# A change to a kernel

A Trainium2 kernel in raw Bass for eight cores. Each change is traced through the code before it is run; then its result is given, and at the end why.

## The inputs

From the reference program:

~~~python
D_MODEL = 1024
BATCH = 16
SEQ = 256
DEPTH = 2
DEC_BATCH = 8
DEC_SEQ = 2048
PAST_LEN = 256
GRID_W = 64
N_CONV_LAYERS = (DEPTH + 1) // 2
N_ATTN_LAYERS = DEPTH // 2
SC_WIDTH = D_MODEL // 2
SC_KERNEL = 3
CF_WIDTH = D_MODEL // 2
CF_KERNEL = 31
GQA_HEADS = 8
GQA_KV_HEADS = 2
GQA_HEAD_DIM = 64
MLA_HEADS = 8
MLA_Q_LORA = 384
MLA_KV_LORA = 256
MLA_NOPE = 64
MLA_ROPE = 32
MLA_V = 64
FFN_HIDDEN = ((8 * D_MODEL // 3 + 255) // 256) * 256
ROPE_THETA = 10000.0
NORM_EPS = 1e-6
Q_BLOCK = 128
N_MOD = 6
CONV_IN = 3 * SC_WIDTH + 2 * CF_WIDTH
CONV_MIX = SC_WIDTH + CF_WIDTH
GQA_Q = GQA_HEADS * GQA_HEAD_DIM
GQA_KV = GQA_KV_HEADS * GQA_HEAD_DIM
ATTN_IN = GQA_Q + 2 * GQA_KV + MLA_Q_LORA + MLA_KV_LORA + MLA_ROPE
ATTN_MIX = GQA_Q + MLA_HEADS * MLA_V
def setup_inputs(seed: int = 0) -> dict:
    key = jax.random.key(seed)
    ks = iter(jax.random.split(key, 40))
    f32 = jnp.float32
    def nrm(shape, scale=1.0):
        return jax.random.normal(next(ks), shape, f32) * scale
    def gain(shape):
        return 1.0 + nrm(shape, 0.05)
    na, nc = N_ATTN_LAYERS, N_CONV_LAYERS
    return {
        "x_prompt": nrm((BATCH, SEQ, D_MODEL)),
        "x_sample": nrm((DEC_BATCH, DEC_SEQ, D_MODEL)),
        "cache_gqa_k": nrm((DEC_BATCH, na, PAST_LEN, GQA_KV_HEADS, GQA_HEAD_DIM)),
        "cache_gqa_v": nrm((DEC_BATCH, na, PAST_LEN, GQA_KV_HEADS, GQA_HEAD_DIM)),
        "cache_mla_ckv": nrm((DEC_BATCH, na, PAST_LEN, MLA_KV_LORA)),
        "cache_mla_krope": nrm((DEC_BATCH, na, PAST_LEN, MLA_ROPE)),
        "c": nrm((DEC_BATCH, D_MODEL)),
        "c_ctx": nrm((D_MODEL,)),
        "ada_w": nrm((DEPTH, D_MODEL, N_MOD * D_MODEL), 0.5 * D_MODEL ** -0.5),
        "ada_b": nrm((DEPTH, N_MOD * D_MODEL), 0.02),
        "norm_pre": gain((DEPTH, 2, D_MODEL)),
        "norm_post": gain((DEPTH, 2, D_MODEL)),
        "conv_w_in": nrm((nc, D_MODEL, CONV_IN), D_MODEL ** -0.5),
        "conv_sc_w": nrm((nc, SC_KERNEL, SC_WIDTH), SC_KERNEL ** -0.5),
        "conv_cf_b_in": nrm((nc, 2 * CF_WIDTH), 0.02),
        "conv_cf_dw_w": nrm((nc, CF_KERNEL, CF_WIDTH), CF_KERNEL ** -0.5),
        "conv_cf_dw_b": nrm((nc, CF_WIDTH), 0.02),
        "conv_cf_ln_g": gain((nc, CF_WIDTH)),
        "conv_cf_ln_b": nrm((nc, CF_WIDTH), 0.02),
        "conv_w_out": nrm((nc, CONV_MIX, D_MODEL), CONV_MIX ** -0.5),
        "conv_b_out": nrm((nc, D_MODEL), 0.02),
        "attn_w_in": nrm((na, D_MODEL, ATTN_IN), D_MODEL ** -0.5),
        "attn_q_norm": gain((na, GQA_HEAD_DIM)),
        "attn_k_norm": gain((na, GQA_HEAD_DIM)),
        "attn_q_a_norm": gain((na, MLA_Q_LORA)),
        "attn_w_q_b": nrm((na, MLA_Q_LORA, MLA_HEADS * (MLA_NOPE + MLA_ROPE)), MLA_Q_LORA ** -0.5),
        "attn_kv_a_norm": gain((na, MLA_KV_LORA)),
        "attn_w_kv_b": nrm((na, MLA_KV_LORA, MLA_HEADS * (MLA_NOPE + MLA_V)), MLA_KV_LORA ** -0.5),
        "attn_w_out": nrm((na, ATTN_MIX, D_MODEL), ATTN_MIX ** -0.5),
        "ffn_w_gate": nrm((DEPTH, D_MODEL, FFN_HIDDEN), D_MODEL ** -0.5),
        "ffn_w_up": nrm((DEPTH, D_MODEL, FFN_HIDDEN), D_MODEL ** -0.5),
        "ffn_w_down": nrm((DEPTH, FFN_HIDDEN, D_MODEL), FFN_HIDDEN ** -0.5),
    }
~~~

## The kernel

This version passes the check below. Parts that the changes do not touch are left out, as marked.

~~~python
import numpy as np
import concourse.bass as bass
import concourse.mybir as mybir
from concourse.bass_utils import run_bass_kernel_spmd
F32 = mybir.dt.float32
BF16 = mybir.dt.bfloat16
AF = mybir.ActivationFunctionType
ALU = mybir.AluOpType
D = 1024
NS = 2048
NP_ = 512
NT = NS + NP_
FF = 2816
NHC = FF // 128
EPS = 1e-6
THETA = 10000.0
NK = 256 + NT
ARENA0 = 16512
ARENA1 = 229344
PADS31 = [15 + 512 * i for i in range(4)] + [2078, 2349]
PADS3 = [1 + 512 * i for i in range(4)] + [2050, 2307]
FFN_GROUPS = [[(0, 0, 512, 0), (512, 512, 512, 0), (2048, 1024, 256, 1)],
              [(1024, 0, 512, 0), (1536, 512, 512, 0), (2304, 1024, 256, 1)]]
ATT_BLOCKS = [(gt, gi, lt, n, v) for gi, g in enumerate(FFN_GROUPS) for (gt, lt, n, v) in g]
LAT_BLOCKS = [b for b in ATT_BLOCKS if b[4] == 0]
CTX_BLOCKS = [b for b in ATT_BLOCKS if b[4] == 1]
CONV_BLOCKS = LAT_BLOCKS + CTX_BLOCKS
SWAP16 = [(i + 16) % 32 for i in range(32)]
SWAP8 = [i + 8 if i % 16 < 8 else i - 8 for i in range(32)]
def _heads():
    for who in ("g", "m"):
        for p in range(4):
            for blk in LAT_BLOCKS[:2] + [None] + LAT_BLOCKS[2:]:
                for hh in range(2):
                    yield who, p, 2 * p + hh, blk
HEADS = list(_heads())
LAT_NO = {b[0]: i for i, b in enumerate(LAT_BLOCKS)}
UNITS = []
# ... lines 39 to 45 left out
LAST_UNIT = {_u[0]: _n for _n, _u in enumerate(UNITS)}
FIRST_UNIT = {_u[0]: _n for _n, _u in reversed(list(enumerate(UNITS)))}
PREP = {}
# ... lines 49 to 52 left out
COLS = {}
NCOL = 0
# ... lines 55 to 59 left out
def _rope_consts():
# ... lines 61 to 64 left out
    for half in (32, 16):
        C = np.zeros((128, NS), np.float64)
        S = np.zeros((128, NS), np.float64)
# ... lines 68 to 77 left out
class Sig:
    def __init__(self, nc, name, marks):
        self.h = nc.alloc_semaphore(name)
        self.name = name
        self.n = 0
        self.known = marks.get(name)
        self.mine = {}
    def inc(self, key, by=1):
        self.n += by
        self.mine[key] = self.n
        return self.h, by
    def at(self, key):
        return self.h, (0 if self.known is None else self.known[key])
class Banks:
    def __init__(self, ids, book, of):
        self.ids = ids
        self.i = 0
        self.book = book
        self.of = of
        self.free = []
    def take(self, key, sig, sig_key, width=1):
        at = self.i % len(self.ids)
        b = self.ids[at]
        self.i += width
        self.free = []
        for k in range(b, b + width):
            if k in self.book and self.book[k] not in self.free:
                self.free.append(self.book[k])
            self.book[k] = (sig, sig_key)
        self.of[key] = b
        return b
class Riders:
    def __init__(self):
        self.queue = ([], [])
        self.live = []
        self.since = [0, 0]
        self.need = [0, 0]
        self.done = [0, 0]
    def push(self, gen, gap, lane=0):
        self.queue[lane].append((gen, gap))
    def tick(self, times=1):
        for _ in range(times):
            for lane in range(2):
                if self.queue[lane] and self.since[lane] >= self.need[lane]:
                    gen, self.need[lane] = self.queue[lane].pop(0)
                    self.live.append((gen, lane))
                    self.since[lane] = 0
                self.since[lane] += 1
            for gen, lane in list(self.live):
                if next(gen, "end") == "end":
                    self.live.remove((gen, lane))
                    self.done[lane] += 1
    def drain(self, upto=None):
        while (self.queue[0] or self.queue[1] or self.live) if upto is None else self.done[0] < upto:
            self.tick()
def idle(ticks):
    for _ in range(ticks):
        yield
def build_pass(marks):
    nc = bass.Bass("TRN2", target_bir_lowering=False)
    def din(name, shape):
        return nc.dram_tensor(name, list(shape), F32, kind="ExternalInput").ap()
    def dout(name, shape):
        return nc.dram_tensor(name, list(shape), F32, kind="ExternalOutput").ap()
# ... lines 142 to 167 left out
    nk_d = dout("nk", [128, NP_])
    nv_d = dout("nv", [128, 4, 128])
    nckv_d = dout("nckv", [128, 2, NP_])
    nkr_d = dout("nkr", [32, NP_])
    x_scr = nc.dram_tensor("x_scr", [3, 128, 8 * NT], F32).ap()
    def x_block(t, gt, n):
        return t[:, 8 * gt:8 * (gt + n)].rearrange("p (c n) -> p c n", c=8)
# ... lines 175 to 177 left out
    def sb(name, shape, dt, at=None):
        n_sb[0] += 1
        n = (int(np.prod(shape[1:])) * size[dt] + 63) // 64 * 64
        o = off[0] if at is None else at
        if at is None:
            off[0] += n
        assert o + n <= ARENA1, (name, o + n)
        return nc.alloc_sbuf_tensor_at("%s_%d" % (name, n_sb[0]), list(shape), dt, offset=o)
# ... lines 186 to 202 left out
    tmpf = [sb("tmpf%d" % i, [128, 512], F32) for i in range(4)]
# ... lines 204 to 207 left out
    krf = sb("krf", [128, 512], F32, at=S0 + 4096)
    P0 = off[0]
    iot = sb("iot", [128, 128], F32, at=P0)
    HB = [sb("HB%d" % i, [128, 8, 1280], BF16, at=P0 + i * 20480) for i in range(2)]
# ... lines 212 to 231 left out
    QM = HB
    o += 2 * 20480
    QG = [sb("QG%d" % i, [128, 4, 1280], BF16, at=o + i * 10240) for i in range(2)]
    rk = [sb("rk%d" % j, [128, 512], F32, at=o + j * 2048) for j in range(4)]
    vout = sb("vout", [128, 4, 128], F32, at=o + 8192)
    kout = sb("kout", [128, NP_], F32, at=o + 10240)
    ckvo = sb("ckvo", [128, 2, NP_], F32, at=o + 12288)
    o += 2 * 10240
    KG = sb("KG", [128, 4, NK], BF16, at=o)
    oKG = [sb("oKG%d" % i, [128, 4, 1280], BF16, at=o + i * 10240) for i in range(2)]; o += 4 * NK * 2
    VG = sb("VG", [128, 22, 192], BF16, at=o)
    wout1 = sb("wout1", [128, 8, D], BF16, at=o - 4 * NK * 2 + 20480); o += 22 * 192 * 2
    ckvT = sb("ckvT", [128, 2, NK], BF16, at=o); o += 2 * NK * 2
    KM = [sb("KM%d" % i, [96, NK], BF16, at=o + i * NK * 2) for i in range(4)]
# ... lines 246 to 256 left out
    nsw = [sb("nsw%d" % i, [128, 512], F32, at=NSW0 + i * 2048) for i in range(2)]
    o = X0
    VM = [sb("VM%d" % i, [128, 22, 192], BF16, at=o + i * 8448) for i in range(2)]; o += 2 * 8448
# ... lines 260 to 265 left out
    def cat1(kc, grp, lt, n):
        return QG[grp][:, kc, lt:lt + n] if kc < 4 else QM[grp][:, 2 * (kc - 4), lt:lt + n]
    def o1(c, grp, lt, n):
        return QM[grp][:, 2 * c + 1, lt:lt + n] if c < 4 else oKG[grp][:, c - 4, lt:lt + n]
    psum = nc.alloc_psum_tensor("psum", [128, 8, 512], F32)
    ps = [psum[:, i, :] for i in range(8)]
    book, of = {}, {}
    bk = Banks(range(6), book, of)
# ... lines 274 to 280 left out
    def cv(name, i=0):
        return colv[:, COLS[name] + i:COLS[name] + i + 1]
    def A_(l, s, c, v):
        return Acoef[:, l, s, c, v:v + 1]
    def B_(l, s, c, v):
        return mod[:, l, 3 * s * 8 + c, v:v + 1]
    def G_(l, s, c, v):
        return Gcoef[:, l, s, c, v:v + 1]
    sigs = []
    def sig(name):
        s = Sig(nc, name, marks)
        sigs.append(s)
        return s
# ... lines 294 to 302 left out
    x_st = [sig("x_stored%d" % i) for i in range(2)]
# ... lines 304 to 306 left out
    nt = sig("norm_scaled")
# ... lines 308 to 341 left out
    km = sig("k_projected")
    ks = sig("k_stats_summed")
    ka = sig("k_act")
    kd = sig("k_dve")
# ... lines 346 to 348 left out
    o_st = sig("cache_out_stored")
# ... lines 350 to 355 left out
    qac = sig("q_act")
    qd = sig("q_dve")
# ... lines 358 to 369 left out
    jobs = [(("in", b[0]), None, (0, 0), b) for b in CONV_BLOCKS]
    for sub_layer, after in (((0, 0), (0, 1)), ((0, 1), (1, 0)), ((1, 0), (1, 1)), ((1, 1), None)):
# ... lines 372 to 374 left out
    GAP = {}
# ... lines 376 to 385 left out
    N_BEFORE = (6 + 6, 6 + 6 + 6 + 6)
    n_in = len(CONV_BLOCKS)
    def ada_slot(ng):
        return ng if ng < 8 else ng % 4
    def gap(no):
        return GAP[jobs[no][0]]
    def down_steps(l, gi):
        g = FFN_GROUPS[gi]
        if (l, gi) == (1, 1):
            return [(nch, [g[0], g[2]]) for nch in range(8)] + [(nch, [g[1]]) for nch in range(8)]
        return [(nch, g) for nch in range(8)]
    def norm_bank(no):
        if jobs[no][1] == (1, 1) and jobs[no][3][1]:
            return ba
        return bn1 if jobs[no][1] == (0, 0) and jobs[no][3][1] else bn
    def h_key(l, s, gt):
        return {(0, 0): "in", (0, 1): (0, 0), (1, 0): (0, 1), (1, 1): (1, 0)}[l, s], gt
    def out_pair(sub_layer, c, grp, lt, n):
        if sub_layer == (1, 0):
            if c < 4:
                return HB[grp][:, 2 * c + 1:2 * c + 4:2, lt:lt + n]
            return oKG[grp][:, c - 4:c - 2, lt:lt + n]
        return HB[grp][:, c:c + 2, lt:lt + n]
    def out_chunk(sub_layer, c, grp, lt, n):
        return o1(c, grp, lt, n) if sub_layer == (1, 0) else HB[grp][:, c, lt:lt + n]
# ... lines 411 to 415 left out
            def sums(part):
                bank = norm_bank(no)
                b = bank.take((key, part), nrs, (key, part, "ln"))
                for u in bank.free:
                    pe.wait_ge(*u[0].at(u[1]))
                for c in range(0, 8, 2):
                    pe.wait_ge(*nsq[part].at((key, c)))
                    buf = (nsqA, nsqB)[part][sq_i[part] % 4]
                    sq_i[part] += 1
                    for i in range(2):
                        m = pe.matmul(ps[b][:, :n], ones_b[:], buf[:, i, :n], start=(c + i == 0), stop=(c + i == 7))
                    m.then_inc(*nsm.inc((key, part, c)))
# ... lines 428 to 535 left out
        for no in range(n_in):
            side.push(norm(no), gap(no))
        last = len(CONV_BLOCKS) - 1
        for bi, (gt, grp, lt, n, v) in enumerate(CONV_BLOCKS):
# ... lines 540 to 589 left out
        for bi in range(last + 1):
# ... lines 591 to 630 left out
        for bi, (gt, grp, lt, n, v) in enumerate(ATT_BLOCKS):
# ... lines 632 to 682 left out
        def latent_queries(bi):
            (gt, grp, lt, n, v) = ATT_BLOCKS[bi]
            pe.wait_ge(*qd.at(("qa", gt, 2)))
            if bi == 0:
                pe.wait_ge(*qb_ld.at("all"))
            for p in range(4):
                b = bq.take(("qn", gt, p), *((qac, ("qn", gt, p)) if p < 2 else (qd, ("qn", gt, p))))
                for u in bq.free:
                    pe.wait_ge(*u[0].at(u[1]))
                for kc in range(3):
                    i = pe.matmul(ps[b][:, :n], wqb[:, kc, p * 128:(p + 1) * 128], qab[bi % 2][:, kc, :n],
                                  start=(kc == 0), stop=(kc == 2))
                i.then_inc(*q2.inc(("qn", gt, p)))
            for c in range(2):
                b = bq.take(("qr", gt, c), qac, ("qr", gt, c))
                for u in bq.free:
                    pe.wait_ge(*u[0].at(u[1]))
                for kc in range(3):
                    i = pe.matmul(ps[b][:, :n], wqb[:, kc, 512 + c * 128:512 + (c + 1) * 128], qab[bi % 2][:, kc, :n],
                                  start=(kc == 0), stop=(kc == 2))
                i.then_inc(*q2.inc(("qr", gt, c)))
        pe.wait_ge(*qw_ld.at("all"))
        pe.wait_ge(*nrs.at((h_key(1, 0, 2304), 1, "ln")))
        for bi, (gt, grp, lt, n, v) in enumerate(ATT_BLOCKS):
            h = QM[grp]
            def project(key, w, c):
                for kc in range(8):
                    i = pe.matmul(ps[b][:, :n], w[:, kc, c * 128:(c + 1) * 128], h[:, kc, lt:lt + n], start=(kc == 0), stop=(kc == 7))
                i.then_inc(*qm.inc(key))
            def head_sums(c0):
                b = bq.take(("qst", gt, c0), qac, ("ln", gt, c0), 2)
                for u in bq.free:
                    pe.wait_ge(*u[0].at(u[1]))
                for c in (c0, c0 + 1):
                    pe.wait_ge(*qac.at(("sq", gt, c)))
                    pe.matmul(ps[b + c - c0][:, :n], blk64_b[:], sqb[0][:, c, :n], start=True, stop=True).then_inc(*qs.inc((gt, c)))
# ... lines 719 to 808 left out
    def early_norms(side, norm, last_norm):
        for no in range(len(jobs) - 3, len(jobs) - 1):
            side.push(norm(no), gap(no))
        side.push(last_norm(), 0, 1)
    def first_job(l, gi):
        return N_BEFORE[l] + 3 * gi
    def act_prog(act):
# ... lines 816 to 818 left out
        def squares(no, part, c, src):
            key, n = jobs[no][0], jobs[no][3][3]
            h = hist[part]
            if len(h) >= 4:
                act.wait_ge(*nsm.at(h[-4]))
            act.activation((nsqA, nsqB)[part][len(h) % 4][:, :, :n], src, AF.Square).then_inc(*nsq[part].inc((key, c)))
            h.append((key, part, c))
        def norm(no):
            key, sub_layer, after, (gt, grp, lt, n, v) = jobs[no]
            def rstd(part):
                act.wait_ge(*nsm.at((key, part, 6)))
                if no and jobs[no - 1][1 + part] is not None:
                    act.wait_ge(*(nx, nt)[part].at((jobs[no - 1][0], 7)))
                r = nrsb[part][:, :n]
                act.activation(r, ps[bn.of[(key, part)]][:, :n], AF.Ln, bias=epsc[:, 0:1], scale=1.0 / D).then_inc(*nrs.inc((key, part, "ln")))
                act.wait_ge(*nrs.at((key, part, "ln")))
                act.activation(r, r, AF.Exp, scale=-0.5).then_inc(*nrs.inc((key, part, "exp")))
# ... lines 836 to 931 left out
        for no in range(n_in):
            side.push(norm(no), gap(no))
        last = len(CONV_BLOCKS) - 1
        for bi, (gt, grp, lt, n, v) in enumerate(CONV_BLOCKS):
# ... lines 936 to 981 left out
        for bi in range(len(CONV_BLOCKS)):
# ... lines 983 to 1005 left out
        for bi, (gt, grp, lt, n, v) in enumerate(ATT_BLOCKS):
# ... lines 1007 to 1041 left out
        def latent_queries(bi):
            (gt, grp, lt, n, v) = ATT_BLOCKS[bi]
            for p in range(2):
                act.wait_ge(*q2.at(("qn", gt, p)))
                for hh in range(2):
                    act.activation(QM[grp][0:64, 2 * p + hh, lt:lt + n], ps[bq.of[("qn", gt, p)]][64 * hh:64 * hh + 64, :n], AF.Copy
                                   ).then_inc(*qac.inc(("qn", gt, p)))
            for c in range(2):
                if bi:
                    act.wait_ge(*qd.at(("rp", ATT_BLOCKS[bi - 1][0], c)))
                    act.wait_ge(*qp.at(("r", ATT_BLOCKS[bi - 1][0], c)))
                act.wait_ge(*q2.at(("qr", gt, c)))
                act.activation(rpf[c][:, :n], ps[bq.of[("qr", gt, c)]][:, :n], AF.Copy).then_inc(*qac.inc(("qr", gt, c)))
        for bi, (gt, grp, lt, n, v) in enumerate(ATT_BLOCKS):
# ... lines 1056 to 1063 left out
            for c in range(4):
# ... lines 1065 to 1069 left out
                p = ps[bq.of[("q", gt, c)]][:, :n]
                act.activation(sqb[0][:, c, :n], p, AF.Square).then_inc(*qac.inc(("sq", gt, c)))
                act.activation(ntmp[c][:, :n], p, AF.Copy, scale=cv("qn")).then_inc(*qac.inc(("qf", gt, c)))
            def head_rstd(c0):
                act.wait_ge(*qs.at((gt, c0 + 1)))
                b = bq.of[("qst", gt, c0)]
                act.activation(qrs[:, c0:c0 + 2, :n], psum[:, b:b + 2, :n], AF.Ln, bias=epsc[:, 0:1], scale=1.0 / 64
                               ).then_inc(*qac.inc(("ln", gt, c0)))
                act.wait_ge(*qac.at(("ln", gt, c0)))
                act.activation(qrs[:, c0:c0 + 2, :n], qrs[:, c0:c0 + 2, :n], AF.Exp, scale=-0.5).then_inc(*qac.inc(("rs", gt, c0)))
            for c in range(3):
                act.wait_ge(*qm.at(("qa", gt, c)))
# ... lines 1082 to 1084 left out
                p = ps[bq.of[("qa", gt, c)]][:, :n]
                act.activation(sqb[1][:, c, :n], p, AF.Square).then_inc(*qac.inc(("sqa", gt, c)))
                act.activation(qaf[:, c, :n], p, AF.Copy).then_inc(*qac.inc(("qaf", gt, c)))
                if c == 0:
                    head_rstd(0)
# ... lines 1090 to 1093 left out
            act.activation(rsb[0][:, :n], ps[bq.of[("qast", gt)]][:, :n], AF.Ln, bias=epsc[:, 0:1], scale=1.0 / 384
                           ).then_inc(*qac.inc(("lna", gt)))
            act.wait_ge(*qac.at(("lna", gt)))
            act.activation(rsb[0][:, :n], rsb[0][:, :n], AF.Exp, scale=-0.5).then_inc(*qac.inc(("rsa", gt)))
        latent_queries(len(ATT_BLOCKS) - 1)
        act.wait_ge(*qd.at("all"))
        act.wait_ge(*o_st.at("all"))
        for u, (j, kc, (gt, grp, lt, n, v), first, last) in enumerate(UNITS):
            if u >= 4:
# ... lines 1103 to 1112 left out
    def dve_prog(dve):
# ... lines 1114 to 1116 left out
        def post(no, part):
# ... lines 1118 to 1121 left out
            for c in range(8):
# ... lines 1123 to 1126 left out
                dve.scalar_tensor_tensor(t, out_chunk((l, s), c, grp, lt, n), G_(l, s, c, v), nrsb[part][:, :n],
                                         ALU.mult, ALU.mult).then_inc(*ntp.inc((key, c)))
                dve.wait_ge(*ntp.at((key, c)))
                dve.tensor_tensor(x[:, c, :n], x[:, c, :n], t, ALU.add).then_inc(*nx.inc((key, c)))
                if c % 2:
                    yield
        def last_norm():
            yield from idle(20)
            yield from post(len(jobs) - 1, 1)
        def norm(no):
# ... lines 1137 to 1149 left out
            for c in range(8):
# ... lines 1151 to 1154 left out
                dve.scalar_tensor_tensor(t, x[:, c, :n], A_(l, s, c, v), nrsb[1][:, :n],
                                         ALU.mult, ALU.mult).then_inc(*nt.inc((key, c)))
                if c % 2:
                    yield
# ... lines 1159 to 1227 left out
        dve.wait_ge(*iota_ok.at(0))
        dve.tensor_scalar(ident_b[:], iot[:], 0.0, None, ALU.is_equal).then_inc(*const_ok.inc("all"))
        for ci in range(4):
            dve.memset(zpad[ci][:], 0.0).then_inc(*pad0.inc("z"))
        dve.wait_ge(*c_ld.at("all"))
        dve.wait_ge(*const_ok.at("all"))
        def taps(ci):
            for j in range(31):
                dve.tensor_scalar((dg, dgo)[ci % 2][:, j, :], ident_b[:], cv("dww", j * 4 + ci), None, ALU.mult
                                  ).then_inc(*dgs.inc(("dw", ci)))
# ... lines 1238 to 1240 left out
        dve.wait_ge(*pad0.at("z"))
        dve.wait_ge(*const_ok.at("all"))
        for no in range(n_in):
            side.push(norm(no), gap(no))
        last = len(CONV_BLOCKS) - 1
        for bi, (gt, grp, lt, n, v) in enumerate(CONV_BLOCKS):
            side.drain(bi + 1)
            for ci in range(4):
                side.tick()
                dve.wait_ge(*cact.at(("s", ci, bi)))
                dve.scalar_tensor_tensor(zpad[ci][:, PADS31[bi]:PADS31[bi] + n], ps[bk.of[("a", ci, bi)]][:, :n], cv("cfbin", ci),
                                         tmpf[ci][:, :n], ALU.add, ALU.mult).then_inc(*zg.inc((ci, bi)))
                side.tick()
            if bi == 0:
# ... lines 1255 to 1259 left out
        for ci in range(4):
# ... lines 1261 to 1266 left out
            elif ci == 2:
                for j in range(12):
                    dve.tensor_scalar(dg[:, j, :], ident_b[:], cv("scw", j % 3 * 4 + j // 3), None, ALU.mult).then_inc(*dgs.inc(("sc", j // 3)))
        side.drain()
        dve.wait_ge(*dwm.at((3, last)))
        dve.memset(ppad[:], 0.0).then_inc(*pad0.inc("p"))
        dve.wait_ge(*pad0.at("p"))
        def layer_norm(bi):
            (gt, grp, lt, n, v) = CONV_BLOCKS[bi]
            yield from idle(3)
            dve.wait_ge(*lna.at(("m", bi)))
            dve.tensor_tensor(nrsb[1][:, :n], rsb[0][:, :n], rsb[0][:, :n], ALU.mult).then_inc(*lnv.inc(("mm", bi)))
            yield
            dve.wait_ge(*lnv.at(("mm", bi)))
# ... lines 1281 to 1292 left out
            for ci in range(4):
                dve.wait_ge(*lnv.at(("sub", bi, ci)))
                dve.tensor_tensor(ntmp[ci][:, :n], ntmp[ci][:, :n], rsb[1][:, :n], ALU.mult).then_inc(*lnv.inc(("mul", bi, ci)))
            yield
            yield
        for bi in range(last + 1):
            side.push(layer_norm(bi), 4)
        for ci in range(4):
            if ci:
                dve.wait_ge(*scm.at((ci - 1, last)))
            for k in range(last + 3):
                if k <= last:
                    n = CONV_BLOCKS[k][3]
                    dve.wait_ge(*cin.at(("xa", ci, k)))
                    dve.wait_ge(*cact.at(("gc", ci, k)))
                    dve.tensor_tensor(ppad[:, PADS3[k]:PADS3[k] + n], ps[bk.of[("xa", ci, k)]][:, :n], tmpf[k % 2][:, :n],
                                      ALU.mult).then_inc(*pw.inc((ci, k)))
                if k >= 2:
                    bi = k - 2
                    (gt, grp, lt, n, v) = CONV_BLOCKS[bi]
                    dve.wait_ge(*scm.at((ci, bi)))
                    dve.wait_ge(*cact.at(("gb", ci, bi)))
                    dve.tensor_tensor(cat0[:, ci, gt:gt + n], ps[bk.of[("sc", ci, bi)]][:, :n], tmpf[2 + bi % 2][:, :n],
                                      ALU.mult).then_inc(*yaw.inc((ci, bi)))
                side.tick()
        side.drain()
        dve.wait_ge(*cin.at(("gb", 3, last)))
        wout(0, "cbout")
        ffn(0)
        for bi, (gt, grp, lt, n, v) in enumerate(ATT_BLOCKS):
            if bi == 3:
                side.drain()
            k0 = 256 + gt
            c0 = gt - NS
            side.tick(10)
            dve.wait_ge(*ka.at(("kf", gt)))
            if v == 0:
                dve.stream_shuffle(tmpf[1][:, :n], tmpf[0][:, :n], SWAP16).then_inc(*kd.inc(("ksh", gt)))
                dve.wait_ge(*rk_ld.at(gt))
                dve.wait_ge(*kd.at(("ksh", gt)))
                dve.tensor_tensor(tmpf[1][:, :n], tmpf[1][:, :n], rk[1][:, :n], ALU.mult).then_inc(*kd.inc(("kb", gt)))
                dve.wait_ge(*kp.at(("k", gt)))
                dve.wait_ge(*kd.at(("kb", gt)))
                dve.tensor_tensor(tmpf[1][:, :n], tmpf[1][:, :n], tmpf[2][:, :n], ALU.add).then_inc(*kd.inc(("kc", gt)))
                dve.wait_ge(*ka.at(("krf", gt)))
                dve.stream_shuffle(tmpf[3][64:96, :n], krf[64:96, :n], SWAP8).then_inc(*kd.inc(("rsh", gt)))
                dve.wait_ge(*kd.at(("rsh", gt)))
                dve.tensor_tensor(tmpf[3][64:96, :n], tmpf[3][64:96, :n], rk[3][64:96, :n], ALU.mult).then_inc(*kd.inc(("rb", gt)))
                dve.wait_ge(*kp.at(("r", gt)))
                dve.wait_ge(*kd.at(("rb", gt)))
                dve.tensor_tensor(KM[0][64:96, k0:k0 + n], tmpf[3][64:96, :n], krf[64:96, :n], ALU.add).then_inc(*kd.inc(("rdone", gt)))
                dve.wait_ge(*ka.at(("krs", gt)))
                dve.wait_ge(*kd.at(("kc", gt)))
                for g in range(2):
                    r0 = 64 * g
                    dve.tensor_tensor(KG[r0:r0 + 64, 3 * g, k0:k0 + n], tmpf[1][r0:r0 + 64, :n], rsb[0][r0:r0 + 64, :n], ALU.mult
                                      ).then_inc(*kd.inc(("kdone", gt)))
            else:
                dve.wait_ge(*ka.at(("krf", gt)))
                dve.tensor_copy(KM[0][64:96, k0:k0 + n], krf[64:96, c0:c0 + n]).then_inc(*kd.inc(("rdone", gt)))
                dve.wait_ge(*ka.at(("krs", gt)))
                dve.tensor_tensor(kout[:, c0:c0 + n], tmpf[0][:, :n], rsb[0][:, :n], ALU.mult).then_inc(*kd.inc(("ko", gt)))
                dve.wait_ge(*kd.at(("ko", gt)))
                for g in range(2):
                    r0 = 64 * g
                    dve.tensor_copy(KG[r0:r0 + 64, 3 * g, k0:k0 + n], kout[r0:r0 + 64, c0:c0 + n]).then_inc(*kd.inc(("kdone", gt)))
            dve.wait_ge(*ka.at(("crs", gt)))
            for cc in range(2):
                p = ps[bk.of[("c", gt, cc)]][:, :n]
                if v == 0:
                    dve.scalar_tensor_tensor(ckvT[:, cc, k0:k0 + n], p, cv("kvan", cc), rsb[1][:, :n], ALU.mult, ALU.mult
                                             ).then_inc(*kd.inc(("cn", gt, cc)))
                else:
                    dve.scalar_tensor_tensor(ckvo[:, cc, c0:c0 + n], p, cv("kvan", cc), rsb[1][:, :n], ALU.mult, ALU.mult
                                             ).then_inc(*kd.inc(("cn", gt, cc)))
                    dve.wait_ge(*kd.at(("cn", gt, cc)))
                    dve.tensor_copy(ckvT[:, cc, k0:k0 + n], ckvo[:, cc, c0:c0 + n]).then_inc(*kd.inc(("co", gt, cc)))
            dve.wait_ge(*km.at(("v", gt)))
            nv = n // 128
            pv = ps[bk.of[("v", gt)]][:, 0:n].rearrange("p (t g d) -> p t g d", t=nv, g=2)
            if v:
                dve.tensor_copy(vout[:, c0 // 128:c0 // 128 + nv, :].rearrange("p t (g d) -> p t g d", g=2), pv).then_inc(*kd.inc(("vo", gt)))
            for g in range(2):
                dve.tensor_copy(VG[:, k0 // 128:k0 // 128 + nv, 128 * g:128 * g + 64], pv[:, :, g, :]).then_inc(*kd.inc(("v", gt)))
            side.tick(4)
        def latent_queries(bi):
            (gt, grp, lt, n, v) = ATT_BLOCKS[bi]
            for p in range(2, 4):
                dve.wait_ge(*q2.at(("qn", gt, p)))
                for hh in range(2):
                    dve.tensor_copy(QM[grp][0:64, 2 * p + hh, lt:lt + n], ps[bq.of[("qn", gt, p)]][64 * hh:64 * hh + 64, :n]
                                    ).then_inc(*qd.inc(("qn", gt, p)))
            for c in range(2):
                dve.wait_ge(*qac.at(("qr", gt, c)))
                if bi:
                    dve.wait_ge(*qrow.at(ATT_BLOCKS[bi - 1][0]))
                if v == 0:
                    dve.stream_shuffle(nrsb[c][:, :n], rpf[c][:, :n], SWAP8).then_inc(*qd.inc(("rsh", gt, c)))
                    dve.wait_ge(*qd.at(("rsh", gt, c)))
                    dve.tensor_tensor(nrsb[c][:, :n], nrsb[c][:, :n], rq[LAT_NO[gt] % 2][3][:, :n], ALU.mult).then_inc(*qd.inc(("rb", gt, c)))
                    dve.wait_ge(*qp.at(("r", gt, c)))
                    dve.wait_ge(*qd.at(("rb", gt, c)))
                    dve.tensor_tensor(rpb[:, c, :n], rpf[c][:, :n], nrsb[c][:, :n], ALU.add).then_inc(*qd.inc(("rp", gt, c)))
                else:
                    dve.tensor_copy(rpb[:, c, :n], rpf[c][:, :n]).then_inc(*qd.inc(("rp", gt, c)))
        for bi, (gt, grp, lt, n, v) in enumerate(ATT_BLOCKS):
            for c in range(4):
                dve.wait_ge(*qac.at(("qf", gt, c)))
                if v == 0:
                    t = nsw[c % 2]
                    dve.stream_shuffle(t[:, :n], ntmp[c][:, :n], SWAP16).then_inc(*qd.inc(("sh", gt, c)))
                    dve.wait_ge(*rq_ld[LAT_NO[gt] % 2].at(gt))
                    dve.wait_ge(*qd.at(("sh", gt, c)))
                    dve.tensor_tensor(t[:, :n], t[:, :n], rq[LAT_NO[gt] % 2][1][:, :n], ALU.mult).then_inc(*qd.inc(("b", gt, c)))
                    dve.wait_ge(*qp.at(("q", gt, c)))
                    dve.wait_ge(*qd.at(("b", gt, c)))
                    dve.tensor_tensor(t[:, :n], ntmp[c][:, :n], t[:, :n], ALU.add).then_inc(*qd.inc(("c", gt, c)))
                    dve.wait_ge(*qac.at(("rs", gt, c // 2 * 2)))
                    dve.wait_ge(*qd.at(("c", gt, c)))
                    dve.tensor_tensor(QG[grp][:, c, lt:lt + n], t[:, :n], qrs[:, c, :n], ALU.mult).then_inc(*qd.inc(("QG", gt, c)))
                else:
                    dve.wait_ge(*qac.at(("rs", gt, c // 2 * 2)))
                    dve.tensor_tensor(QG[grp][:, c, lt:lt + n], ntmp[c][:, :n], qrs[:, c, :n], ALU.mult).then_inc(*qd.inc(("QG", gt, c)))
            if bi:
                latent_queries(bi - 1)
            dve.wait_ge(*qac.at(("rsa", gt)))
            for c in range(3):
                if bi >= 2:
                    dve.wait_ge(*q2.at(("qr", ATT_BLOCKS[bi - 2][0], 1)))
                dve.scalar_tensor_tensor(qab[bi % 2][:, c, :n], qaf[:, c, :n], cv("qan", c), rsb[0][:, :n], ALU.mult, ALU.mult
                                         ).then_inc(*qd.inc(("qa", gt, c)))
        latent_queries(len(ATT_BLOCKS) - 1)
        dve.wait_ge(*qd.at(("rp", 2304, 1)))
        dve.tensor_copy(epsc[:], epsc[:]).then_inc(*qd.inc("all"))
        def invert(j):
            who, p, h, blk = HEADS[j]
            lrow = 0 if (h // 4 if who == "g" else h % 2) else 64
            dve.wait_ge(*pvm.at(LAST_UNIT[j]))
            if j >= 2:
                dve.wait_ge(*ctw.at(j - 2))
            o = 64 * (h % 2)
            dve.reciprocal(ntmp[j % 2][o:o + 64, :], ps[bv.of[("O", j)]][lrow:lrow + 64, :]).then_inc(*rcp.inc(j))
        def write(j):
            who, p, h, blk = HEADS[j]
            orow = 64 if (h // 4 if who == "g" else h % 2) else 0
            o = 64 * (h % 2)
            dve.wait_ge(*rcp.at(j))
            if who == "g" and h % 2 == 0:
                dve.wait_ge(*sm.at(LAST_UNIT[j + 1]))
            for (gt, grp, lt, n, v), c0 in ([(blk, 0)] if blk is not None else [(CTX_BLOCKS[0], 0), (CTX_BLOCKS[1], 256)]):
                dve.tensor_tensor(cat1(p + (4 if who == "m" else 0), grp, lt, n)[o:o + 64, :], ps[bv.of[("O", j)]][orow:orow + 64, c0:c0 + n],
                                  ntmp[j % 2][o:o + 64, c0:c0 + n], ALU.mult).then_inc(*ctw.inc(j))
        def latent_kv(p, step):
            if step == 0 and p >= 2:
# ... lines 1447 to 1449 left out
            if step < 6:
                c0, cn = step * 512, min(512, NK - step * 512)
                for hh in range(2):
                    dve.tensor_copy(KM[p % 2 * 2 + hh][0:64, c0:c0 + cn], b[64 * hh:64 * hh + 64, :cn]).then_inc(*prd.inc((p, step)))
            else:
                t0 = 4 * (step - 6)
# ... lines 1456 to 1474 left out
    def pool_prog(pool):
        last_q = []
        def rope_rows(pool, bi):
            (gt, grp, lt, n, v) = ATT_BLOCKS[bi]
            for c in range(2):
                if v == 0:
                    pool.wait_ge(*qac.at(("qr", gt, c)))
                    pool.wait_ge(*qd.at(("rsh", gt, c)))
                    pool.wait_ge(*qp.at(last_q[-1]))
                    pool.tensor_tensor(rpf[c][:, :n], rpf[c][:, :n], rq[LAT_NO[gt] % 2][2][:, :n], ALU.mult).then_inc(*qp.inc(("r", gt, c)))
                    last_q.append(("r", gt, c))
                else:
                    qp.mine[("r", gt, c)] = qp.n
# ... lines 1488 to 1490 left out
        def ada0(ng):
            if ng >= 8:
                pool.wait_ge(*ada_mm.at((0, ng - 4 if ng >= 12 else ng - 8)))
            pool.dma_start(out=awb0[ada_slot(ng)][:], in_=ada_w_d[0, ng]).then_inc(*aw_ld[ada_slot(ng)].inc(ng, 16))
# ... lines 1495 to 1550 left out
        pool.dma_start(out=wkr[:], in_=wkr_d).then_inc(*kw_ld.inc("r", 16))
        pool.dma_start(out=wv[:], in_=wv_d).then_inc(*kw_ld.inc("all", 16))
        pool.wait_ge(*dnm.at((0, 7, 2304)))
        pool.dma_start(out=wckv[:], in_=wckv_d).then_inc(*cw_ld.inc("all", 16))
        pool.memset(KG[64:128, 0, :], 0.0).then_inc(*vm1.inc("z0"))
        pool.memset(KG[64:128, 2, :], 0.0).then_inc(*vm1.inc("z2"))
        pool.memset(KG[0:64, 1, :], 0.0).then_inc(*vm1.inc("z1"))
        pool.memset(KG[0:64, 3, :], 0.0).then_inc(*vm1.inc("z3"))
        pool.wait_ge(*vm1.at("z3"))
        pool.memset(VG[:, :, 64:128], 1.0).then_inc(*vm1.inc("VG"))
        for g in range(2):
            for par in range(2):
                r0 = 64 * par
                pool.dma_start(out=KG[r0:r0 + 64, 2 * g + par, 0:256], in_=ckT_d[r0:r0 + 64, g, :]).then_inc(*cst_ld.inc("k", 16))
            pool.dma_start(out=VG[:, 0:2, 128 * g:128 * g + 64], in_=cv_d[:, :, g, :]).then_inc(*cst_ld.inc("v", 16))
        pool.dma_start(out=ckvT[:, :, 0:256], in_=cckvT_d).then_inc(*cst_ld.inc("c", 16))
        pool.dma_start(out=KM[0][64:96, 0:256], in_=ckrT_d).then_inc(*cst_ld.inc("all", 16))
        pool.dma_start(out=wq[:], in_=wq_d).then_inc(*qw_ld.inc("q", 16))
        pool.dma_start(out=wqa[:], in_=wqa_d).then_inc(*qw_ld.inc("all", 16))
        for bi, (gt, grp, lt, n, v) in enumerate(ATT_BLOCKS):
            k0 = 256 + gt
            if v == 0:
                pool.wait_ge(*vm1.at("VG"))
                if bi:
                    pool.wait_ge(*kp.at(("r", LAT_BLOCKS[LAT_NO[gt] - 1][0])))
                pool.wait_ge(*rk_ld.at(gt))
                pool.wait_ge(*ka.at(("kf", gt)))
                pool.tensor_tensor(tmpf[2][:, :n], tmpf[0][:, :n], rk[0][:, :n], ALU.mult).then_inc(*kp.inc(("k", gt)))
                pool.wait_ge(*ka.at(("krf", gt)))
                pool.wait_ge(*kd.at(("rsh", gt)))
                pool.wait_ge(*kp.at(("k", gt)))
                pool.tensor_tensor(krf[64:96, :n], krf[64:96, :n], rk[2][64:96, :n], ALU.mult).then_inc(*kp.inc(("r", gt)))
            pool.wait_ge(*kd.at(("kdone", gt)))
            pool.dma_start(out=KG[64:128, 1, k0:k0 + n], in_=KG[0:64, 0, k0:k0 + n]).then_inc(*kdup.inc((gt, 0), 16))
            pool.dma_start(out=KG[0:64, 2, k0:k0 + n], in_=KG[64:128, 3, k0:k0 + n]).then_inc(*kdup.inc("all", 16))
        pool.wait_ge(*km.at(("v", 2304)))
        pool.wait_ge(*nt.at((h_key(1, 0, 2304), 7)))
        pool.dma_start(out=wqb[:], in_=wqb_d).then_inc(*qb_ld.inc("b", 16))
        pool.dma_start(out=wkvb[:], in_=wkvb_d).then_inc(*qb_ld.inc("all", 16))
        for bi, (gt, grp, lt, n, v) in enumerate(ATT_BLOCKS):
            if v == 0:
                pool.wait_ge(*rq_ld[LAT_NO[gt] % 2].at(gt))
                for c in range(4):
                    pool.wait_ge(*qac.at(("qf", gt, c)))
                    pool.wait_ge(*qd.at(("sh", gt, c)))
                    pool.wait_ge(*(qp.at(last_q[-1]) if last_q else kp.at(("r", 1536))))
                    pool.tensor_tensor(ntmp[c][:, :n], ntmp[c][:, :n], rq[LAT_NO[gt] % 2][0][:, :n], ALU.mult).then_inc(*qp.inc(("q", gt, c)))
                    last_q.append(("q", gt, c))
            else:
# ... lines 1600 to 1606 left out
        for i in range(1, 4):
            pool.dma_start(out=KM[i][64:96, :], in_=KM[0][64:96, :]).then_inc(*krow.inc("rope", 16))
        pool.wait_ge(*qd.at("all"))
        pool.wait_ge(*q2.at(("qr", 2304, 1)))
        pool.wait_ge(*qp.at(last_q[-1]))
# ... lines 1612 to 1619 left out
    def sp_prog(sp):
        sp.dma_start(out=colv[:], in_=cols_d).then_inc(*c_ld.inc("all", 16))
        def load(no):
            key, sub_layer, after, (gt, grp, lt, n, v) = jobs[no]
            if no >= 2:
                before = jobs[no - 2]
                if before[1] is not None:
                    sp.wait_ge(*x_st[no % 2].at(before[0]))
                if before[2] is not None:
                    sp.wait_ge(*nt.at((before[0], 7)))
            src = x_d if sub_layer in (None, (0, 0)) else x_scr[2 * sub_layer[0] + sub_layer[1] - 1]
            if sub_layer not in (None, (0, 0)):
                at = job_no[(((0, 0), (0, 1), (1, 0))[2 * sub_layer[0] + sub_layer[1] - 1], gt)]
                sp.wait_ge(*x_st[at % 2].at(jobs[at][0]))
            sp.dma_start(out=xblk[no % 2][:, :, :n], in_=x_block(src, gt, n)).then_inc(*x_ld[no % 2].inc(key, 16))
        def store(no):
            key, sub_layer, after, (gt, grp, lt, n, v) = jobs[no]
            dst = y_d if after is None else x_scr[2 * sub_layer[0] + sub_layer[1]]
            if no == len(jobs) - 1:
                for c in (0, 4):
                    sp.wait_ge(*nx.at((key, c + 3)))
                    sp.dma_start(out=x_block(dst, gt, n)[:, c:c + 4, :], in_=xblk[no % 2][:, c:c + 4, :n]
                                 ).then_inc(*x_st[no % 2].inc(key, 16))
                return
            sp.wait_ge(*nx.at((key, 7)))
            sp.dma_start(out=x_block(dst, gt, n), in_=xblk[no % 2][:, :, :n]).then_inc(*x_st[no % 2].inc(key, 16))
        def rope_k(gt):
            if gt == 0:
                sp.wait_ge(*dnm.at((0, 7, 2304)))
            else:
                before = LAT_BLOCKS[LAT_NO[gt] - 1][0]
                sp.wait_ge(*kd.at(("rdone", before)))
                sp.wait_ge(*kp.at(("r", before)))
                sp.wait_ge(*rk_ld.at(before))
            for j, src in enumerate((C64_d, S64_d, C32_d, S32_d)):
                sp.dma_start(out=rk[j][:], in_=src[:, gt:gt + 512]).then_inc(*rk_ld.inc(gt, 16))
        def rope_q(gt):
            i = LAT_NO[gt]
            if i >= 2:
                before = LAT_BLOCKS[i - 2][0]
                sp.wait_ge(*qd.at(("rp", before, 1)))
                sp.wait_ge(*rq_ld[i % 2].at(before))
            for j, src in enumerate((C64_d, S64_d, C32_d, S32_d)):
                sp.dma_start(out=rq[i % 2][j][:], in_=src[:, gt:gt + 512]).then_inc(*rq_ld[i % 2].inc(gt, 16))
        def rope_out(gt, n):
            c0 = gt - NS
            sp.wait_ge(*ka.at(("krf", gt)))
            sp.dma_start(out=nkr_d[:, c0:c0 + n], in_=krf[64:96, c0:c0 + n]).then_inc(*okr_st.inc(gt, 16))
        last_pp = n_in + 12
        for no in range(last_pp - 1):
            if no >= 2 and jobs[no - 2][1] is not None:
                store(no - 2)
            load(no)
        rope_k(0)
        rope_k(512)
        store(last_pp - 3)
        load(last_pp - 1)
        store(last_pp - 2)
        rope_k(1024)
        store(last_pp - 1)
        rope_out(2048, 256)
        rope_k(1536)
        rope_out(2304, 256)
        for gt, cn in ((2048, 0), (2304, 256)):
            sp.wait_ge(*kd.at(("v", gt)))
        sp.dma_start(out=nk_d, in_=kout[:]).then_inc(*o_st.inc("k", 16))
        sp.dma_start(out=nckv_d, in_=ckvo[:]).then_inc(*o_st.inc("c", 16))
        sp.dma_start(out=nv_d, in_=vout[:]).then_inc(*o_st.inc("all", 16))
        for no in (last_pp - 2, last_pp - 1):
            sp.wait_ge(*nt.at((jobs[no][0], 7)))
            sp.wait_ge(*x_st[no % 2].at(jobs[no][0]))
        for i in range(2):
            rope_q(LAT_BLOCKS[i][0])
        for bi, (gt, grp, lt, n, v) in enumerate(ATT_BLOCKS):
            sp.wait_ge(*qd.at(("rp", gt, 1)))
            sp.wait_ge(*qm.at(("qa", gt, 2)))
            for h in range(8):
                sp.dma_start(out=QM[grp][64:96, h, lt:lt + n], in_=rpb[32 * (h % 4):32 * (h % 4) + 32, h // 4, :n]
                             ).then_inc(*qrow.inc(gt, 16))
            if v == 0 and LAT_NO[gt] + 2 < 4:
                rope_q(LAT_BLOCKS[LAT_NO[gt] + 2][0])
        sp.wait_ge(*pvm.at(len(UNITS) - 1))
        for no in range(last_pp, len(jobs) + 2):
            if no >= last_pp + 2:
                store(no - 2)
            if no < len(jobs):
                load(no)
        for i in range(2):
            sp.wait_ge(x_st[i].h, max(x_st[i].n, 1))
    with nc.Block() as block:
        block.tensor(pe_prog)
        block.scalar(act_prog)
        block.vector(dve_prog)
        block.gpsimd(pool_prog)
        block.sync(sp_prog)
    return nc, {s.name: s.mine for s in sigs}
def build_nc():
    _, marks = build_pass({})
    nc, again = build_pass(marks)
    assert marks == again
    return nc
_NC_CACHE = {}
def kernel(x_prompt, x_sample, cache_gqa_k, cache_gqa_v, cache_mla_ckv, cache_mla_krope, c, c_ctx,
# ... lines 1723 to 1733 left out
    def kmajor(w):
        w = f(w)
        return g(w.reshape(w.shape[0] // 128, 128, w.shape[1]).transpose(1, 0, 2))
# ... lines 1737 to 1785 left out
    R = res.results
# ... lines 1787 to 1791 left out
    nv = [np.asarray(R[i]["nv"]).transpose(1, 0, 2).reshape(NP_, 128) for i in range(8)]
# ... lines 1793 to 1800 left out
~~~

## The check

Each version is built for the chip and then run in the instruction-level simulator with its race detector on. The run must end, and the outputs must be finite and agree with the reference within bounds. A version can fail by a data race, a semaphore race, a deadlock, NaN or inf, wrong values, a read of memory that it has not written, or a refusal by the build. The simulator fills memory that was never written with NaN and refuses most reads of bytes that still belong to an earlier tile.

## Change 1, to the kernel above

~~~diff
--- before.py
+++ after.py
@@ -1325,19 +1325,27 @@
             k0 = 256 + gt
             c0 = gt - NS
             side.tick(10)
-            dve.wait_ge(*ka.at(("kf", gt)))
             if v == 0:
+                dve.wait_ge(*ka.at(("krf", gt)))
+                dve.stream_shuffle(tmpf[3][64:96, :n], krf[64:96, :n], SWAP8).then_inc(*kd.inc(("rsh", gt)))
+                dve.wait_ge(*ka.at(("kf", gt)))
                 dve.stream_shuffle(tmpf[1][:, :n], tmpf[0][:, :n], SWAP16).then_inc(*kd.inc(("ksh", gt)))
                 dve.wait_ge(*rk_ld.at(gt))
+                dve.wait_ge(*kd.at(("rsh", gt)))
+                dve.tensor_tensor(tmpf[3][64:96, :n], tmpf[3][64:96, :n], rk[3][64:96, :n], ALU.mult).then_inc(*kd.inc(("rb", gt)))
                 dve.wait_ge(*kd.at(("ksh", gt)))
                 dve.tensor_tensor(tmpf[1][:, :n], tmpf[1][:, :n], rk[1][:, :n], ALU.mult).then_inc(*kd.inc(("kb", gt)))
+            dve.wait_ge(*km.at(("v", gt)))
+            nv = n // 128
+            pv = ps[bk.of[("v", gt)]][:, 0:n].rearrange("p (t g d) -> p t g d", t=nv, g=2)
+            if v:
+                dve.tensor_copy(vout[:, c0 // 128:c0 // 128 + nv, :].rearrange("p t (g d) -> p t g d", g=2), pv).then_inc(*kd.inc(("vo", gt)))
+            for g in range(2):
+                dve.tensor_copy(VG[:, k0 // 128:k0 // 128 + nv, 128 * g:128 * g + 64], pv[:, :, g, :]).then_inc(*kd.inc(("v", gt)))
+            if v == 0:
                 dve.wait_ge(*kp.at(("k", gt)))
                 dve.wait_ge(*kd.at(("kb", gt)))
                 dve.tensor_tensor(tmpf[1][:, :n], tmpf[1][:, :n], tmpf[2][:, :n], ALU.add).then_inc(*kd.inc(("kc", gt)))
-                dve.wait_ge(*ka.at(("krf", gt)))
-                dve.stream_shuffle(tmpf[3][64:96, :n], krf[64:96, :n], SWAP8).then_inc(*kd.inc(("rsh", gt)))
-                dve.wait_ge(*kd.at(("rsh", gt)))
-                dve.tensor_tensor(tmpf[3][64:96, :n], tmpf[3][64:96, :n], rk[3][64:96, :n], ALU.mult).then_inc(*kd.inc(("rb", gt)))
                 dve.wait_ge(*kp.at(("r", gt)))
                 dve.wait_ge(*kd.at(("rb", gt)))
                 dve.tensor_tensor(KM[0][64:96, k0:k0 + n], tmpf[3][64:96, :n], krf[64:96, :n], ALU.add).then_inc(*kd.inc(("rdone", gt)))
@@ -1367,13 +1375,6 @@
                                              ).then_inc(*kd.inc(("cn", gt, cc)))
                     dve.wait_ge(*kd.at(("cn", gt, cc)))
                     dve.tensor_copy(ckvT[:, cc, k0:k0 + n], ckvo[:, cc, c0:c0 + n]).then_inc(*kd.inc(("co", gt, cc)))
-            dve.wait_ge(*km.at(("v", gt)))
-            nv = n // 128
-            pv = ps[bk.of[("v", gt)]][:, 0:n].rearrange("p (t g d) -> p t g d", t=nv, g=2)
-            if v:
-                dve.tensor_copy(vout[:, c0 // 128:c0 // 128 + nv, :].rearrange("p t (g d) -> p t g d", g=2), pv).then_inc(*kd.inc(("vo", gt)))
-            for g in range(2):
-                dve.tensor_copy(VG[:, k0 // 128:k0 // 128 + nv, 128 * g:128 * g + 64], pv[:, :, g, :]).then_inc(*kd.inc(("v", gt)))
             side.tick(4)
         def latent_queries(bi):
             (gt, grp, lt, n, v) = ATT_BLOCKS[bi]
@@ -1396,21 +1397,27 @@
                 else:
                     dve.tensor_copy(rpb[:, c, :n], rpf[c][:, :n]).then_inc(*qd.inc(("rp", gt, c)))
         for bi, (gt, grp, lt, n, v) in enumerate(ATT_BLOCKS):
-            for c in range(4):
-                dve.wait_ge(*qac.at(("qf", gt, c)))
-                if v == 0:
-                    t = nsw[c % 2]
+            for k in range(5):
+                if k < 4 and v == 0:
+                    c, t = k, nsw[k % 2]
+                    dve.wait_ge(*qac.at(("qf", gt, c)))
+                    if c >= 2:
+                        dve.wait_ge(*qd.at(("QG", gt, c - 2)))
                     dve.stream_shuffle(t[:, :n], ntmp[c][:, :n], SWAP16).then_inc(*qd.inc(("sh", gt, c)))
                     dve.wait_ge(*rq_ld[LAT_NO[gt] % 2].at(gt))
                     dve.wait_ge(*qd.at(("sh", gt, c)))
                     dve.tensor_tensor(t[:, :n], t[:, :n], rq[LAT_NO[gt] % 2][1][:, :n], ALU.mult).then_inc(*qd.inc(("b", gt, c)))
+                if k and v == 0:
+                    c, t = k - 1, nsw[(k - 1) % 2]
                     dve.wait_ge(*qp.at(("q", gt, c)))
                     dve.wait_ge(*qd.at(("b", gt, c)))
                     dve.tensor_tensor(t[:, :n], ntmp[c][:, :n], t[:, :n], ALU.add).then_inc(*qd.inc(("c", gt, c)))
                     dve.wait_ge(*qac.at(("rs", gt, c // 2 * 2)))
                     dve.wait_ge(*qd.at(("c", gt, c)))
                     dve.tensor_tensor(QG[grp][:, c, lt:lt + n], t[:, :n], qrs[:, c, :n], ALU.mult).then_inc(*qd.inc(("QG", gt, c)))
-                else:
+                if k and v:
+                    c = k - 1
+                    dve.wait_ge(*qac.at(("qf", gt, c)))
                     dve.wait_ge(*qac.at(("rs", gt, c // 2 * 2)))
                     dve.tensor_tensor(QG[grp][:, c, lt:lt + n], ntmp[c][:, :n], qrs[:, c, :n], ALU.mult).then_inc(*qd.inc(("QG", gt, c)))
             if bi:
@@ -1678,6 +1685,11 @@
         rope_k(1024)
         store(last_pp - 1)
         rope_out(2048, 256)
+        for no in (last_pp - 2, last_pp - 1):
+            sp.wait_ge(*nt.at((jobs[no][0], 7)))
+            sp.wait_ge(*x_st[no % 2].at(jobs[no][0]))
+        for i in range(2):
+            rope_q(LAT_BLOCKS[i][0])
         rope_k(1536)
         rope_out(2304, 256)
         for gt, cn in ((2048, 0), (2304, 256)):
@@ -1685,11 +1697,6 @@
         sp.dma_start(out=nk_d, in_=kout[:]).then_inc(*o_st.inc("k", 16))
         sp.dma_start(out=nckv_d, in_=ckvo[:]).then_inc(*o_st.inc("c", 16))
         sp.dma_start(out=nv_d, in_=vout[:]).then_inc(*o_st.inc("all", 16))
-        for no in (last_pp - 2, last_pp - 1):
-            sp.wait_ge(*nt.at((jobs[no][0], 7)))
-            sp.wait_ge(*x_st[no % 2].at(jobs[no][0]))
-        for i in range(2):
-            rope_q(LAT_BLOCKS[i][0])
         for bi, (gt, grp, lt, n, v) in enumerate(ATT_BLOCKS):
             sp.wait_ge(*qd.at(("rp", gt, 1)))
             sp.wait_ge(*qm.at(("qa", gt, 2)))
~~~

### Trace

**1. The diff, in order.**
- K loop, DVE, start: the `("kf", gt)` wait moves under `v == 0`. The `krf` shuffle into `tmpf[3][64:96]` moves ahead of the `tmpf[1]` chain, and its multiply by `rk[3]` ahead of that chain's multiply by `rk[1]`.
- K loop, V part: the wait on `km`, the copies to `vout` and `VG`, and the incs `("vo", gt)` and `("v", gt)` on `kd` move from the end of a block to before `kc`/`rdone`.
- Q loop, DVE: `for c in range(4)` becomes a five-trip skewed loop over `nsw[0..1]`, with a new wait on `("QG", gt, c - 2)`.
- SP: the `nt`/`x_st` waits and `rope_q` of blocks 0 and 512 move before `rope_k(1536)`.

**2. The `krf`/`tmpf[3]` part.** Could `tmpf[3][64:96]` be overwritten too early? Its reader in the K loop is the DVE add that increments `("rdone", gt)`, earlier in the same DVE stream; what would order the next block's shuffle behind it is the wait for `("krf", gt)`, whose ACT side is left out. Before the shuffle reads `krf`, `("krf", gt)` is waited for. The Pool multiplies `krf` in place only after `kd.at(("rsh", gt))`, which follows the shuffle. The multiply by `rk[3]` keeps both waits: `rk_ld.at(gt)` and `("rsh", gt)`. The final add waits on `kp ("r", gt)` and `("rb", gt)`. No cycle arises: Pool's `("k", gt)` needs `kf` and `rk_ld`, and its `("r", gt)` needs `rsh`, issued before any DVE wait on `kp`. The rest is closed on the printed lines.

**3. The removed `kf` wait for context blocks.** With `v == 1`, `tmpf[0]` is read by the `kout` multiply, behind `ka.at(("krs", gt))`. The ACT K loop is left out, so the position of `krs` after `kf` on `ka` is not printed. `rsb[0]`, the rstd, comes from statistics of the same projection, which suggests it; no finding rests on this.

**4. The V copies earlier: can the DVE now block PE?** The wait `km.at(("v", gt))` now precedes `rdone`, `kdone` and `cn`. If the V bank could be taken only after a `cn` of the same block, a cycle would result. The PE K loop and its `bk.take` calls are left out, so this stays undecided and is not counted.

**5. Every wait keyed on `("v", gt)`.** `Sig.at` returns the counter value after that key's last inc. Moving an inc earlier in the stream lowers the value. Who used it for more than V? The printed SP lines are:

`for gt, cn in ((2048, 0), (2304, 256)): sp.wait_ge(*kd.at(("v", gt)))`

followed by DMAs from `kout`, `ckvo` and `vout`. No other wait stands between.

Count of `kd` incs in this loop, in block order 0, 512, 2048, 1024, 1536, 2304:
- A latent block: `ksh, kb, kc, rsh, rb, rdone` is 6, `kdone` 2, `cn` 2, `v` 2, in all 12.
- A context block: `rdone` 1, `ko` 1, `kdone` 2, `cn`/`co` 4, `vo` 1, `v` 2, in all 11.
- After the first five blocks: 12 + 12 + 11 + 12 + 12 = 59.

Before the change, block 2304 ended with `v` at 70, after `ko` (61) and both `cn` (64, 66). The SP wait thus covered everything.

After the change the order in block 2304 is `vo` 60, `v` 61 and 62, `rdone` 63, `ko` 64, `kdone` 65 and 66, `cn` 67, `co` 68, `cn` 69, `co` 70. `kd.at(("v", 2304))` is 62, relative to the loop's start.

**6. Does something else order the SP DMAs behind `ko` and `cn`?**
- `rope_out(2304, 256)` waits for `ka ("krf", 2304)`, an ACT event that the DVE itself awaits before `rdone`. It lies ahead of `ko`.
- `rope_k(1536)` waits for `rdone`, `kp` and `rk_ld` of block 1024, two blocks earlier in the stream than `ko` of 2304.
- The moved `nt`/`x_st` waits concern norm jobs. DVE drains its riders at `bi == 3`, before block 1024. They do not follow `ko` of 2304 either.
- The wait on `("v", 2048)` is earlier still.

So at 62 SP may issue `sp.dma_start(out=nk_d, in_=kout[:])`, which reads columns 256:512 while DVE has still to run `dve.tensor_tensor(kout[:, c0:c0 + n], ...)` with `c0 = 256`, itself waiting on `krs`. Likewise `nckv_d` reads `ckvo[:, :, 256:512]` before the `cn` writes at 67 and 69. Columns 0:256 come from block 2048, wholly before 59 in value, and are ordered. `vout` is ordered, since `vo` is at 60. The Trainium skill's overview page says that engines have their own streams and synchronize only through semaphores; here no semaphore value links the pair. This is a read/write race on `kout` and on `ckvo`.

**7. Q loop.** For c = 0: sh0, b0. Trip 1: sh1, b1, then c0 and QG0. Trip 2: wait QG0, sh2 into `nsw[0]`, b2, then c1, QG1. Trip 4: c3, QG3. `nsw[0]` is last read by QG0's multiply, which the new wait covers. Pool's in-place multiply of `ntmp[c]` waits on `("sh", gt, c)`, and the DVE add waits on `("q", gt, c)`. From DVE, Pool's multiply waits only for `sh`, beside `qf`, `rq_ld` and its own previous product, so no cycle arises there. Context trips k = 1..4 give c = 0..3 with the same two waits as before. Sound.

**8. SP move.** Could `rope_q` ahead of `rope_k(1536)` hang? Its waits need the last norms, whose loads and stores precede it on SP and whose DVE part is drained before block 1024. Nothing there needs `rk` of 1536. The address of `rq` is in left-out lines, so whether an earlier fill meets another user cannot be decided. It adds nothing to the verdict.

**9. Weighing.** The deciding fault is the stale meaning of `kd.at(("v", 2304))`: value 62 instead of 70, with `ko` at 64 and the `cn` incs at 67 and 69. The pair is unordered on every schedule. Wrong or old values in `nk`/`nckv` would be its consequence, but the race detector meets the unordered accesses themselves first. The forecast is a data race on `kout`, with `ckvo` next.

Verdict before the run: it fails with a data race (chance of passing: 4 in 100).

### Result

The version read memory that it had not written, or went out of bounds.

~~~text
RuntimeError: Attempt to read data for sbuf tensor kout_85_127 (id: 90) accessed memory that's potentially conflicting with
  - actb_62_104 (line 185, 
~~~

## Trying a fix

Steps 5 and 6 found it: SP passes at 62, before `ko` at 64, so the `kout` read meets bytes of `actb` (message cut). The wait needs `("co", gt, 1)`, 70. The early `rope_q` likewise no longer orders cache-out reads before `QG` overwrites them; DVE must wait.

~~~diff
--- before.py
+++ after.py
@@ -1405,4 +1405,7 @@
                         dve.wait_ge(*qd.at(("QG", gt, c - 2)))
                     dve.stream_shuffle(t[:, :n], ntmp[c][:, :n], SWAP16).then_inc(*qd.inc(("sh", gt, c)))
+                    if bi == 0 and c == 0:
+                        dve.wait_ge(*o_st.at("all"))
+                        dve.wait_ge(*okr_st.at(2304))
                     dve.wait_ge(*rq_ld[LAT_NO[gt] % 2].at(gt))
                     dve.wait_ge(*qd.at(("sh", gt, c)))
@@ -1694,5 +1697,5 @@
         rope_out(2304, 256)
         for gt, cn in ((2048, 0), (2304, 256)):
-            sp.wait_ge(*kd.at(("v", gt)))
+            sp.wait_ge(*kd.at(("co", gt, 1)))
         sp.dma_start(out=nk_d, in_=kout[:]).then_inc(*o_st.inc("k", 16))
         sp.dma_start(out=nckv_d, in_=ckvo[:]).then_inc(*o_st.inc("c", 16))
~~~

Count 70 covers `ko`, both `cn` and `vo`. The DVE waits cover stores from `vout`, `kout` and `ckvo` before `QG` reuses their bytes. SP needs only finished K-loop work for them, so no cycle appears. Reaching 62 shows that the moved V waits did not hang. Left-out waits keyed on `("v", gt)` and the address of `rq` remain the risk; passing is likely. Chance of passing: 82 in 100.

The patched version passed the check.

The run confirms the wait at 70. It tested the two hunks only together, so the DVE waits are not proven alone, and the patched version was not run on a chip. It cures the fault but adds more order than needed: the stores are awaited before chunk 0, although block 0 first meets `vout` in chunk 3. The `okr_st` wait is meant for a reuse of `krf` that no printed line shows, so it rests on a guess.

## Why change 1 failed

The check's text gives the rule: most reads of bytes that still belong to an earlier tile are refused. Before the change, the last `v` inc of a block stood behind every DVE write of that block, so one wait on it covered all three stores.

The second overlap has its own rule: a write into reused bytes must be ordered after the last read of the earlier tile. `vout` at `o + 8192` lies inside chunk 3 of `QG[0]`, bytes 7680 to 10240, of which block 0 writes 7680 to 8704. `kout` and `ckvo` lie in `QG[1]`. The failing run stopped before it could show this.

A chip would be harmed: no wait links the `kout` and `ckvo` stores to the writes of block 2304, so `nk` and `nckv` could receive stale bytes (not run).

The trace in hindsight. Steps 5 and 6 found the right lines, and their counts hold. Step 9 went wrong: "the race detector meets the unordered accesses themselves first" was assumed. A read issued too early finds columns not yet written as `kout`, which sits at a fixed `at=o + 10240` in reused space, and the check lists that as a failure of its own.

Step 7's "Sound" and step 8's "adds nothing" missed the aliasing of `vout` with `QG[0]`, which the printed offsets show. Before the change, DVE's wait on `rq_ld` covered DMAs issued after the three stores on SP. The Trainium skill's DMA page says that within one queue of an engine, a later completion means the earlier descriptor has finished reading. Nothing is ordered across engines, so the cover held ring by ring: stores and loads both span 128 partitions and use all 16 engines. Moving `rope_q` ahead of the stores lost that cover. The patched version supplies it with its `o_st` wait.

To carry over. When increments on one counting semaphore are reordered, recompute each wait keyed on a moved mark and list every write it used to cover. Where the reader is then issued before the first write into reused space, expect the unwritten-read refusal rather than a race report. When a DMA moves ahead of others on its queue, look also for readers that its completion used to cover.
